# A change to a kernel

A Trainium2 kernel in raw Bass. Each change is traced through the code before it is run; then its result is given, and at the end why.

## The inputs

From the reference program:

~~~python
D_MODEL = 1024
BATCH = 1
SEQ = 512
DEPTH = 2
N_META = 16
N_A_LAYERS = DEPTH // 2
N_B_LAYERS = DEPTH - N_A_LAYERS
NORM_EPS = 1e-6
GDN_QK_HEADS = 8
GDN_V_HEADS = 16
GDN_DK = 128
GDN_DV = 128
GDN_CONV = 4
GDN_CHUNK = 64
GDN_QK_W = GDN_QK_HEADS * GDN_DK
GDN_V_W = GDN_V_HEADS * GDN_DV
GDN_CONV_W = 2 * GDN_QK_W + GDN_V_W
GDN_IN_W = GDN_CONV_W + GDN_V_W + 2 * GDN_V_HEADS
MLA_HEADS = 16
MLA_NOPE = 128
MLA_ROPE = 64
MLA_V = 128
MLA_Q_RANK = 256
MLA_KV_RANK = 128
MLA_QK = MLA_NOPE + MLA_ROPE
MLA_V_W = MLA_HEADS * MLA_V
MLA_IN_W = MLA_Q_RANK + MLA_V_W
ROPE_THETA = 10000.0
Q_BLOCK = 128
DEPTH_2 = 1
CTX_LEN = 256
GRID_W = 64
EPS = 1e-6
MIX_WIDTH = D_MODEL
GLA_WIDTH = MIX_WIDTH // 2
DIFF_WIDTH = MIX_WIDTH - GLA_WIDTH
GLA_HEADS = 4
GLA_DV = GLA_WIDTH // GLA_HEADS
GLA_DK = GLA_DV // 2
GLA_QK = GLA_HEADS * GLA_DK
GLA_GATE_RANK = 16
GLA_GATE_NORM = 16.0
GLA_CHUNK = 64
DIFF_HEADS = 4
DIFF_DV = DIFF_WIDTH // DIFF_HEADS
DIFF_DH = DIFF_DV // 2
def setup_inputs(seed=0):
    out = dict(first_inputs(seed))
    for name, value in second_inputs(seed + 1).items():
        if name != "x":
            out[name + "_2"] = value
    return out
def setup_inputs(seed=0):
    import zlib
    import numpy as np
    out = dict(_drawn_inputs(seed))
    spreads = {}
    factors = {'post_norm': 2.68,
     'gdn_out_norm': 2.867,
     'kv_norm': 4.585,
     'kv_latent_norm': 3.91,
     'mla_q_latent_norm': 8.0,
     'ctx_2': 2.813,
     'b_mod_2': 7.285,
     'norm1_g_2': 8.0,
     'gla_gate_up_2': 3.482,
     'gla_gate_bias_2': 8.0,
     'gla_norm_g_2': 8.0,
     'diff_q_norm_g_2': 8.0,
     'diff_k_norm_g_2': 8.0,
     'diff_lambda_q_2': 64.0,
     'diff_lambda_k_2': 8.0,
     'diff_norm_g_2': 64.0,
     'norm2_g_2': 8.0}
    for name, (base, spread) in spreads.items():
        noise = np.random.default_rng([zlib.crc32(name.encode()), seed]).standard_normal(out[name].shape)
        drawn = base * np.exp(spread * noise) if base else spread * noise
        out[name] = __import__('jax').numpy.asarray(drawn.astype(out[name].dtype))
    for name, factor in factors.items():
        out[name] = (out[name] * factor).astype(out[name].dtype)
    return out
~~~

## The kernel

This version passes the check below. Parts that the changes do not touch are left out, as marked.

~~~python
from contextlib import ExitStack
import concourse.bass as bass
import numpy as np
from concourse import mybir
F32 = mybir.dt.float32
ALU = mybir.AluOpType
ACT = mybir.ActivationFunctionType
AX = mybir.AxisListType
P = 128
D = 1024
KD = D // P
SEQ = 512
N_META = 16
# ... lines 14 to 30 left out
FFN = 2816
KF = FFN // P
# ... lines 33 to 35 left out
SLOT = 2048
# ... lines 37 to 86 left out
MASK_W = (2 * GLA_LV + 1) * 32
# ... lines 88 to 117 left out
REUSED = {
# ... lines 119 to 123 left out
    "lam_s": ("vk_d", 40), "dnx": ("st_d", 40), "drope": ("sqo_d", 0), "dmx": ("sq_d", 8), "da": ("gincl_d", 8),
    "osq": ("dmin_d", 40), "oss_d": ("qk_d", 8), "dmerge": ("nprep", 8), "gabs": ("attn_d", 8),
 "gde": ("invP", 48), "kdd_d": ("invT", 96), "snap_d": ("conv", 32),
    "mo0": ("go0", 32), "mo1": ("go1", 32), "mo2": ("go2", 32), "mo3": ("go3", 32), "mout": ("gout", 8),
# ... lines 128 to 134 stand in the diff
    def __init__(self, eng, sem):
        self.eng, self.sem, self.base, self.n = eng, sem, 0, 0
    def link(self, ins):
# ... lines 138 to 144 left out
def two_blocks(nc, t):
    ctx = ExitStack()
    with ctx:
# ... lines 148 to 153 left out
        hn_all = sb("hn_all", KD * TOK2)
        big = sb("big", KF * SEQ)
        ring = sb("ring", 4 * SLOT)
# ... lines 157 to 160 left out
        scr = sb("scr", SCR_N)
        PS = ctx.enter_context(nc.psum_tensor("PS", [P, 8, 512], F32))
# ... lines 163 to 165 left out
        ident = const("ident")
        ones = const("ones")
        hT = res[:, :].rearrange("p (k n) -> p k n", k=KD)
        hn = hn_all[:, 0:KD * L].rearrange("p (k n) -> p k n", k=KD)
# ... lines 170 to 172 left out
        yq = hn_all[:, 0:KD * SEQ].rearrange("p (k n) -> p k n", k=KD)
        slot = [ring[:, s * SLOT:(s + 1) * SLOT] for s in range(4)]
# ... lines 175 to 196 left out
        rstd0 = scr[:, 12 * D:12 * D + L]
# ... lines 198 to 251 left out
        def beside(i, l, part):
# ... lines 253 to 256 left out
            own = lambda name: [(name, i, 0, 1)]
# ... lines 258 to 314 left out
        def up(name, n):
            return s[name], n + REUSED.get(name, (None, 0))[1] + (name in CREDITED)
# ... lines 317 to 322 left out
        def wslot(k, n, kt=KD):
            return slot[k][:, 0:kt * n].rearrange("p (k n) -> p k n", k=kt)
        act_link = dve_link = None
        block = ctx.enter_context(nc.Block())
        def gemm_out_sp(sp, n, w, free_a, free_b):
# ... lines 328 to 330 left out
            for k in range(4):
                sp.dma_start(wslot(k, P, 16), wv[:, :, k * P:(k + 1) * P]).then_inc(s[n + "o%d" % k], 16)
            for k in range(4):
                sp.wait_ge(*up(n + "out", k + 1))
                sp.dma_start(wslot(k, P, 16), wv[:, :, (4 + k) * P:(5 + k) * P]).then_inc(s[n + "o%d" % k], 16)
# ... lines 336 to 366 left out
        def gemm_out_act(act, n, y, shape, bank, beside=None):
            for m in range(KD):
                b = 2 * (m % 2)
                act.wait_ge(*up(n + "out", m + 1))
                nc.scalar.activation(shape(y[:, m, :]), bank(b), ACT.Copy).then_inc(s[n + "out_ev"], 1)
# ... lines 372 to 379 left out
        def gemm_out_dve(dve, n, gain, y, h, width):
# ... lines 381 to 397 left out
            for m in range(KD):
# ... lines 399 to 401 left out
                nc.vector.tensor_tensor(h[:, m, :], h[:, m, :], gtmp[:, m, 0:width], ALU.add).then_inc(s[n + "res"], 1)
        hx = hT[:, :, N_META:L]
# ... lines 404 to 466 left out
        def mla_sp(sp):
# ... lines 468 to 486 left out
            for p in range(2, PAIRS):
                sp.wait_ge(*up("pj", last_piece(2 * p - 3)))
# ... lines 489 to 492 left out
            for k in range(8):
                if k % 2 == 0 and k < 4:
                    sp.wait_ge(*up("pj", last_piece(13) if k == 0 else len(PIECES)))
                if k >= 4:
                    sp.wait_ge(*up("mout", k - 3))
                sp.dma_start(wslot(k % 4, P, 16), wv[:, :, k * P:(k + 1) * P]).then_inc(s["mo%d" % (k % 4)], 16)
        def mla_pe(pe):
# ... lines 500 to 527 left out
            def piece(h, kind, part=None):
# ... lines 529 to 532 left out
                if n > 1 and part != 1:
                    pe.wait_ge(*up("pev", n - 1))
# ... lines 535 to 556 left out
                ins.then_inc(s["pj"], 1)
# ... lines 558 to 571 left out
            def score(n, q):
                j = n % 2
                if q == 0:
                    pe.wait_ge(*up("ex", order_no(n, 2)))
                elif n > 0:
                    pe.wait_ge(*up("ex", order_no(n - 1, 0 if q == 2 else q)))
# ... lines 578 to 581 left out
                ins.then_inc(s["sc"], 1)
            def turn(n, q):
                pe.wait_ge(*up("pn", order_no(n, q)))
                b = 4 if q % 2 else 5
                if 4 * n + (TILES - 1 - q) >= 2:
                    pe.wait_ge(*up("pt", order_no(n, q) - 2))
                for k in range(q + 1):
                    ins = nc.tensor.transpose(PS[:, b, k * P:(k + 1) * P], pr_b[q][:, N_META + k * P:N_META + (k + 1) * P],
                                              ident)
                for m, at in {3: (), 2: ((2, 384),), 1: ((3, 256), (1, 384)), 0: ((0, 128),)}[q]:
                    ins = nc.tensor.transpose(PS[0:N_META, b, at:at + P], pr_b[m][:, 0:N_META], ident)
                ins.then_inc(s["tr"], 1)
# ... lines 594 to 598 left out
            def early(m, a, b):
                if a == 0:
                    pe.wait_ge(*up("mo%d" % m, 16))
                    if m == 0:
                        pe.wait_ge(*up("pev", len(PIECES)))
                    else:
                        pe.wait_ge(*up("ex", order_no(15, 0)))
                out_rows(m, range(a, b))
            for n in range(MLA_HEADS):
                nxt = n + 1 < MLA_HEADS
                pe.wait_ge(*up("pev", last_piece(n)))
# ... lines 610 to 641 left out
                pe.wait_ge(*up("pt", 4 * n + 4))
# ... lines 643 to 672 left out
        def mla_act(act):
# ... lines 674 to 683 left out
            A(two(lat0), halves(0), ACT.Copy).then_inc(s["lat"], 1)
            A(two(latsq0), halves(0), ACT.Square).then_inc(s["latsq"], 1)
            for k in range(2):
                act.wait_ge(*up("md_mm", 3 + k))
                A(latq[:, k, :], PS[:, 4 + k, :], ACT.Copy).then_inc(s["lat"], 1)
                A(latsqq[:, k, :], PS[:, 4 + k, :], ACT.Square).then_inc(s["latsq"], 1)
            act.wait_ge(*up("krf", 1))
            A(two(krr), halves(2), ACT.Copy).then_inc(s["krr"], 1)
            act.wait_ge(*up("lms", 1))
            A(two(latr0), halves(0), ACT.Ln, bias=eps).then_inc(s["lrl"], 1)
            A(latrq, PS[:, 4, :], ACT.Ln, bias=eps).then_inc(s["lrl"], 1)
            act.wait_ge(*up("lrl", 1))
            A(latr0, latr0, ACT.Exp, scale=-0.5).then_inc(s["lrs"], 1)
            act.wait_ge(*up("lrl", 2))
            A(latrq, latrq, ACT.Exp, scale=-0.5).then_inc(s["lrs"], 1)
            def piece(h, kind):
                p, j = divmod(h, 2)
                act.wait_ge(*up("pj", piece_no(h, kind)))
# ... lines 702 to 715 left out
                ins.then_inc(s["pev"], 1)
            def soft(n, q):
                k = 4 * (n % 2) + q
                act.wait_ge(*up("mx", order_no(n, q)))
                if n > 0:
                    act.wait_ge(*up("tr", 4 * (n - 1) + (4, 3, 2, 3)[q]))
                A(pr_b[q], scores(q), ACT.Exp, bias=nms[:, k:k + 1], scale=MLA_SCALE, accum_out=psum_[:, k:k + 1])\
                    .then_inc(s["ex"], 1)
            def turned(n, q):
                act.wait_ge(*up("tr", order_no(n, q)))
# ... lines 726 to 732 left out
                ins.then_inc(s["pt"], 1)
# ... lines 734 to 766 left out
        def mla_dve(dve):
# ... lines 768 to 789 left out
            def rotate(h):
                dve.wait_ge(*up("pj", piece_no(h, "qr")))
                V.tensor_tensor(qr_b[h % 2], PS[:, 7, :], rope[:, N_META:L], ALU.mult).then_inc(s["pev"], 1)
            def maximum(n, q):
                k = 4 * (n % 2) + q
                dve.wait_ge(*up("sc", order_no(n, q)))
# ... lines 796 to 798 left out
                V.tensor_scalar(nms[:, k:k + 1], nm[:, k:k + 1], -MLA_SCALE, None, ALU.mult).then_inc(s["mx"], 1)
            def normalise(n, q):
                k = 4 * (n % 2) + q
                dve.wait_ge(*up("ex", order_no(n, q)))
                link(V.reciprocal(prec[:, k:k + 1], psum_[:, k:k + 1]))
                V.tensor_scalar(pr_b[q], pr_b[q], prec[:, k:k + 1], None, ALU.mult).then_inc(s["pn"], 1)
# ... lines 805 to 826 left out
        modb = mod[:, :].rearrange("p (t c) -> p t c", c=2)
# ... lines 828 to 831 left out
        MSH1, MSC1, MG1, MSH2, MSC2, MG2 = (KD * k for k in range(6))
# ... lines 833 to 836 left out
        T2 = scr[:, 11264:11264 + TAB2_W - MASK_W]
        acos, asin, starts = T2[:, 0:SEQ], T2[:, SEQ:2 * SEQ], T2[:, 2 * SEQ:2 * SEQ + TOK2]
# ... lines 839 to 865 left out
        Elv = [big[:, 4096 + k * D:4096 + (k + 1) * D] for k in range(2)]
# ... lines 867 to 874 left out
        hid = big[:, :].rearrange("p (k n) -> p k n", k=KF)
        sgb = [scr[:, 12288 + k * SEQ:12288 + (k + 1) * SEQ] for k in range(4)]
        xm2 = hn_all[:, 0:KD * SEQ].rearrange("p (k n) -> p k n", k=KD)
# ... lines 878 to 885 stand in the diff
                    (2848, 256, "dv"), (1024, 256, "gr"), (1280, 256, "gr")]
        IN_TILES = []
        seen = {}
# ... lines 889 to 979 left out
        def b2_sp(sp):
            sp.wait_ge(*up("mout", KD))
            sp.wait_ge(*up("mres", KD))
            def in_slot(n):
                at, w, _ = IN_SLOTS[n]
                sp.dma_start(wslot(n % 4, w), w2v[:, :, at:at + w]).then_inc(s["ii%d" % (n % 4)], 16)
# ... lines 986 to 995 left out
            sp.dma_start(T2, t["tables2"][:, MASK_W:TAB2_W]).then_inc(s["tab2_in"], 16)
            sp.dma_start(masks, t["tables2"][:, 0:MASK_W]).then_inc(s["tab2_in"], 16)
            for n in range(4, len(IN_SLOTS)):
                sp.wait_ge(*up("ti", last_tile[n - 4] + 1))
                in_slot(n)
            wo = t["w_out_2"][0].rearrange("(k p) n -> p k n", p=P)
# ... lines 1002 to 1040 stand in the diff
            for k in range(KD):
                pe.wait_ge(*up("sq2_d", k + 2))
                ins = mm(PS[:, 0, :], const("mean_d"), sq2[:, k, CTX:TOK2], start=(k == 0), stop=(k == KD - 1))
            ins.then_inc(s["ms2"], 1)
            def tile(n, ka, kb):
                sl, kind, m, _ = IN_TILES[n]
                w = wslot(sl % 4, IN_SLOTS[sl][1])
# ... lines 1048 to 1196 left out
            def turn(u):
                pe.wait_ge(*up("da", u + 1))
                if u >= 1:
                    pe.wait_ge(*up("dat", u))
                    pe.wait_ge(*up("doe", u))
                for b in range(6):
                    ins = nc.tensor.transpose(scores128(6)[:, b * P:(b + 1) * P], E_b[u % 2][0][:, b * P:(b + 1) * P], ident)
                ins.then_inc(s["dtr"], 1)
# ... lines 1205 to 1218 left out
            def rows_out(m, ks):
                sl = m // 2
                for k in ks:
                    ins = mm(PS[:, MBANK[m % 4], :], wslot(sl % 2, 256)[:, k, (m % 2) * P:(m % 2 + 1) * P], mix[:, k, :],
                             start=(k == 0), stop=(k == KD - 1))
                if ks[-1] == KD - 1:
                    ins.then_inc(s["wo_mm"], 1)
# ... lines 1226 to 1232 left out
            part = {"tile": tile, "lam": lam, "glog": glog, "diag": diag, "lv_b": lv_b, "ktr": ktr, "gds": gds, "out": out,
                    "gms": gms, "ms": ms, "perm": perm, "score": score, "turn": turn, "value": value,
                    "merge_a": merge_a, "mixed": mixed}
            for x in ORDER:
                part.get(x[0], skip)(*x[1:])
# ... lines 1238 to 1242 left out
                pe.wait_ge(*up("x1_d", m - 3))
                rows_out(m, range(KD))
            for k in range(KD):
# ... lines 1246 to 1283 stand in the diff
            A = nc.scalar.activation
            chain = Chain(act, s["act_chain3"])
            link = chain.link
            for k in range(KD):
                act.wait_ge(*up("mres", k + 1))
                A(sq2[:, k, CTX:TOK2], hx[:, k, :], ACT.Square).then_inc(s["sq2_d"], 1)
# ... lines 1290 to 1293 left out
            for k in range(KD):
                for c in range(2):
                    act.wait_ge(*up("mt_d", 2 * k + c + 1))
                    x = slice(CTX, TOK2) if c == 0 else slice(0, CTX)
                    A(xm[:, k, x], mtmp[:, k, x], ACT.Identity, bias=modb[:, MSH1 + k, c:c + 1]).then_inc(s["xm_d"], 1)
            act.wait_ge(*up("lam_s", 1))
            A(lame, lame, ACT.Exp).then_inc(s["lam_e"], 1)
            def tile(n, ka, kb):
# ... lines 1302 to 1306 left out
                if kind == "dv":
                    if n == DV0:
                        act.wait_ge(*up("gds", 10))
                    ins = A(dv[:, m, idx * 256:(idx + 1) * 256], PS[:, b, 0:256], ACT.Copy)
                elif kind == "gv":
                    ins = A(gv[:, m, idx * 256:(idx + 1) * 256], PS[:, b, 0:256], ACT.Copy)
                elif kind == "gq":
                    ins = A(gq[:, idx, :], PS[:, b, :], ACT.Copy, scale=0.125)
                elif kind == "gr":
                    if n == GR0:
                        act.wait_ge(*up("gfin", 1))
                    ins = A(gr[:, idx, :], PS[:, b, :], ACT.Copy)
                elif kind == "dq":
                    ins = A(dq[:, idx, :], PS[:, b, :], ACT.Copy)
                else:
                    o = down if kind == "down" else (gk if kind == "gk" else dk)[:, idx, :]
                    ins = A(two(o), PS[:, b:b + 2, 0:TOK2 // 2], ACT.Copy)
# ... lines 1324 to 1338 left out
            def ktr(z, part):
                b = pair_bank("ktr", 2 * z + part)
                act.wait_ge(*up("gktr", 2 * z + part + 1))
                act.wait_ge(*up(*(("gds", 5) if z == 1 else ("gscan", 4))))
                A(knat2[:, 6 * part:6 * part + 6, :].rearrange("p (b u) n -> p b (u n)", b=2), PS[:, b:b + 2, 0:3 * P],
                  ACT.Copy).then_inc(s["knat2_d"], 1)
# ... lines 1345 to 1371 left out
            def sq(j):
                if j == 2:
                    act.wait_ge(*up("dnx", 4))
                if j == 3:
                    act.wait_ge(*up("gfin", 1))
# ... lines 1377 to 1401 left out
            def turn(u):
                act.wait_ge(*up("dtr", u + 1))
                if u >= 2:
                    act.wait_ge(*up("dpv", u - 1))
                A(aT_b[u % 2], scores128(6)[:, 0:TOK2], ACT.Copy).then_inc(s["dat"], 1)
            def value(u):
                h, q = divmod(u, 4)
                act.wait_ge(*up("dpv", u + 1))
                A(mix[:, 4 + h, q * P:(q + 1) * P], PS[:, 7, 256:384], ACT.Copy).then_inc(s["doe"], 1)
            def gated():
                act.wait_ge(*up("te", NT_IN))
                A(gr, gr, ACT.Silu).then_inc(s["gsil"], 1)
# ... lines 1414 to 1417 left out
            part = {"tile": tile, "glog": glog, "sig_a": sig_a, "kd_a": kd_a, "ktr": ktr, "lv_a": lv_a, "lv_c": lv_c,
                    "out": out, "gms": gms, "sq": sq, "ln": ln, "soft": soft, "turn": turn, "value": value, "gated": gated,
                    "merge_b": merge_b}
            for x in ORDER:
                part.get(x[0], skip)(*x[1:])
            for k in range(KD):
                act.wait_ge(*up("x1_d", k + 1))
                A(sq3[:, k, :], hx[:, k, :], ACT.Square).then_inc(s["sq3_d"], 1)
            act.wait_ge(*up("ms3", 1))
            link(A(rs3, PS[:, 6, :], ACT.Ln, bias=eps))
            A(rs3, rs3, ACT.Exp, scale=-0.5).then_inc(s["rs3_d"], 1)
# ... lines 1429 to 1444 stand in the diff
            link = chain.link
            TT = V.tensor_tensor
            dve.wait_ge(*up("side_ev", SIDES))
            link(TT(modb, modb, cols("bmod").rearrange("p (t o) -> p t o", o=1).broadcast_to([P, 48, 2]), ALU.add))
            link(V.tensor_scalar(A1, modb[:, MSC1:MSC1 + KD, :], 1.0, None, ALU.add))
            link(V.tensor_scalar(A2, modb[:, MSC2:MSC2 + KD, 0], 1.0, None, ALU.add))
            TT(A1, A1, cols("n1g").rearrange("p (t o) -> p t o", o=1).broadcast_to([P, KD, 2]), ALU.mult)
            TT(A2, A2, cols("n2g"), ALU.mult)
# ... lines 1453 to 1456 left out
            for k in range(KD):
                for c in range(2):
                    x = slice(CTX, TOK2) if c == 0 else slice(0, CTX)
                    src = hx[:, k, :] if c == 0 else ctxT[:, k, :]
# ... lines 1461 to 1463 left out
            link(TT(lamp, lamq, lamk, ALU.mult))
            V.tensor_reduce(lame, lamp, AX.X, ALU.add).then_inc(s["lam_s"], 1)
            def lam():
                dve.wait_ge(*up("lam_mm", 1))
                V.tensor_scalar(nlam, PS[:, pair_bank("lam", 0), 0:1], 0.2, -1.0, ALU.add, ALU.mult).then_inc(s["lam_d"], 1)
            def sig_a(z):
                dve.wait_ge(*up("glog_e", 2 * z + 2))
                link(V.tensor_scalar(Yt[:, z], Y[:, z], -1.0, None, ALU.mult))
                TT(Yt[:, z], Yt[:, z], Y[:, z], ALU.min).then_inc(s["gabs"], 1)
            def sig_b(z):
                dve.wait_ge(*up("gln", z + 1))
                dve.wait_ge(*up("tab2_in", 32))
                link(V.scalar_tensor_tensor(out=Y[:, z], in0=Y[:, z], scalar=0.0, in1=Yt[:, z], op0=ALU.min, op1=ALU.subtract))
                link(V.tensor_scalar(Y[:, z], Y[:, z], 1.0 / 16, None, ALU.mult))
                step = 1 if z == 0 else -1
                for k in range(2):
                    V.tensor_tensor_scan(cum[:, z, k, ::step], starts, Y[:, z, k, ::step], 0.0, ALU.mult, ALU.add)\
                        .then_inc(s["gscan"], 1)
            def kd_a(z):
# ... lines 1483 to 1487 left out
                TT(kdd.rearrange("p k (c n) -> p k c n", n=P), cz[:, :, :, e:e + 1].broadcast_to([P, 2, 6, P]), cz,
                   ALU.subtract).then_inc(s["gde"], 1)
            def kd_b(z):
                dve.wait_ge(*up("gdx", 3 * z + 1))
                TT(kdd, kdd, gk, ALU.mult).then_inc(s["kdd_d"], 1)
                dve.wait_ge(*up("gdx", 3 * z + 3))
                TT(qdec[:, z], qdec[:, z], gq, ALU.mult).then_inc(s["gde"], 1)
# ... lines 1495 to 1499 left out
            def lv_a(n):
# ... lines 1501 to 1508 left out
                TT(E[:, :, :, ki, :], ref, cx[:, :, :, ki, :], ALU.subtract).then_inc(s["gexp_in"], 1)
            def lv_b(n):
# ... lines 1511 to 1513 left out
                TT(E[:, :, :, ki, :], E[:, :, :, ki, :], v(gk[:, :, CTX:TOK2])[:, :, :, ki, :], ALU.mult).then_inc(s["gqk"], 1)
# ... lines 1515 to 1553 left out
            def gms():
                og_ = oG.rearrange("p k n -> p (k n)")
                dve.wait_ge(*up("gla_r", 1))
                V.scalar_tensor_tensor(out=og_, in0=og_, scalar=col("glan"), in1=gsq2, op0=ALU.mult, op1=ALU.mult)\
                    .then_inc(s["gfin"], 1)
            def gated():
                og_ = oG.rearrange("p k n -> p (k n)")
                dve.wait_ge(*up("gsil", 1))
                dve.wait_ge(*up("gfin", 1))
                TT(og_, og_, gr.rearrange("p k n -> p (k n)"), ALU.mult).then_inc(s["mix_d"], 1)
# ... lines 1564 to 1569 left out
            def perm(j):
                for n in (2 * j, 2 * j + 1):
# ... lines 1572 to 1578 left out
                    TT(xs, xs, rtmp, ALU.add).then_inc(s["drope"], 1)
# ... lines 1580 to 1586 left out
            def mixture(u):
# ... lines 1588 to 1593 left out
                link(TT(rr[:, 1:2], rr[:, 1:2], nlam, ALU.mult))
                link(V.tensor_scalar(E_b[u % 2][0], E_b[u % 2][0], rr[:, 0:1], None, ALU.mult))
                V.scalar_tensor_tensor(out=E_b[u % 2][0], in0=E_b[u % 2][1], scalar=rr[:, 1:2], in1=E_b[u % 2][0],
                                       op0=ALU.mult, op1=ALU.add).then_inc(s["da"], 1)
# ... lines 1598 to 1608 left out
            def merge_c(h):
# ... lines 1610 to 1613 left out
                link(TT(osq, osq, keep, ALU.mult))
# ... lines 1615 to 1617 left out
            part = {"lam": lam, "sig_a": sig_a, "sig_b": sig_b, "kd_a": kd_a, "kd_b": kd_b, "lv_a": lv_a, "lv_b": lv_b,
                    "diag": diag, "lv_c": lv_c, "blocks": blocks, "gds": gds, "gms": gms, "gated": gated, "nx": nx, "perm": perm,
                    "soft": soft, "mixture": mixture, "merge_a": merge_a, "merge_b": merge_b, "merge_c": merge_c}
            for x in ORDER:
                part.get(x[0], skip)(*x[1:])
            for m in range(KD):
# ... lines 1624 to 1647 stand in the diff
            sp.dma_start(CT[:, :], t["tables"]).then_inc(s["const_in"], 16)
            sp.dma_start(rows_a, t["gdn_conv_w"][0].rearrange("j (t p) -> (j t) p", p=P)).then_inc(s["vec_in"], 16)
            vec = (("pre0", t["pre_norm"][0:1]), ("pre1", t["pre_norm"][1:2]), ("post0", t["post_norm"][0:1]),
                   ("post1", t["post_norm"][1:2]), ("kvn", t["kv_norm"].rearrange("(o n) -> o n", o=1)),
# ... lines 1652 to 1669 left out
            def qk_weights(i):
                w = wslot(0, 256)
                sp.dma_start(w[:, :, 0:P], w_gdn[:, :, i * P:(i + 1) * P]).then_inc(s["s0"], 16)
                sp.dma_start(w[:, :, P:2 * P], w_gdn[:, :, D + i * P:D + (i + 1) * P]).then_inc(s["s0"], 16)
            def v_weights(i):
                sp.dma_start(wslot(1, 256), w_gdn[:, :, 2 * D + i * 256:2 * D + (i + 1) * 256]).then_inc(s["s1"], 16)
            def z_weights(i):
                sp.dma_start(wslot(2, 256), w_gdn[:, :, GDN_Z + i * 256:GDN_Z + (i + 1) * 256]).then_inc(s["s2"], 16)
            def mod_weights(i, j):
                at = i * 768 + j * 256
                sp.dma_start(wslot(3, 256), w_mod[:, :, at:at + 256]).then_inc(s["wm_in"], 16)
# ... lines 1681 to 1687 left out
            sp.dma_start(spill, res[:, :]).then_inc(s["h_out"], 16)
# ... lines 1689 to 1711 left out
            sp.wait_ge(*up("h_out", 16))
# ... lines 1713 to 1717 left out
        def _(pe):
# ... lines 1719 to 1724 left out
            nc.tensor.transpose(PS[:, 0, P:2 * P], rows_b, ident).then_inc(s["vec_tr"], 1)
# ... lines 1726 to 1744 left out
            pe.wait_ge(*up("hn0", 1))
# ... lines 1746 to 1981 left out
        def _(act):
# ... lines 1983 to 1988 left out
            A(vecs[:, 0:2 * P + 4], PS[:, 0, 0:2 * P + 4], ACT.Copy).then_inc(s["vec_ev"], 1)
# ... lines 1990 to 1992 left out
            for n in range(4):
                b = 2 + 2 * (n % 2)
                act.wait_ge(*up("x_tr", n + 2))
                A(hT[:, :, N_META + n * P:N_META + (n + 1) * P],
                  PS[:, b:b + 2, :].rearrange("p b (k n) -> p (b k) n", n=P), ACT.Copy).then_inc(s["x_ev"], 1)
# ... lines 1998 to 2001 left out
            for n, name in enumerate(("c", "cctx")):
                act.wait_ge(*up("csil_z", 1))
                A(csil[:, n::32], cols(name), ACT.Silu).then_inc(s["c_act"], 1)
            act.wait_ge(*up("ms0", 1))
            act_link(A(two(rstd0), halves(6), ACT.Ln, bias=eps))
            A(rstd0, rstd0, ACT.Exp, scale=-0.5).then_inc(s["rstd0"], 1)
# ... lines 2008 to 2018 left out
            A(GV[:, 0:96], PS[0:C, 0, 0:96], ACT.Copy).then_inc(s["act_g"], 1)
# ... lines 2020 to 2027 left out
            def raw(name, n):
# ... lines 2029 to 2036 left out
                A(pre[c % 2][:, 3 + b * HALF:3 + (b + 1) * HALF], src, ACT.Copy).then_inc(s["side_ev"], 1)
            def silu(c, n):
                act.wait_ge(*up("conv", n * 4 + c + 1))
                A(act6[:, c, :], acc[c % 2], ACT.Silu).then_inc(s["silu"], 1)
# ... lines 2041 to 2045 left out
            def zgate(name, n):
# ... lines 2047 to 2050 left out
                A(act6[:, 4 + int(name[1]), b * HALF:(b + 1) * HALF], src, ACT.Silu).then_inc(s["side_ev"], 1)
# ... lines 2052 to 2067 left out
            def natural(name, n):
# ... lines 2069 to 2071 left out
                A(o, PS[0:C, side_bank(name, n), 0:HC * P], ACT.Copy).then_inc(s["side_ev"], 1)
# ... lines 2073 to 2079 left out
            def mod_row(name, n):
                ready(name, n)
                j = int(name[1])
                A(modrow[:, 256 * j:256 * j + 256], PS[:, side_bank(name, n), 0:256], ACT.Copy).then_inc(s["side_ev"], 1)
            def mod_cols(n):
                ready("mt", n)
                A(mod[:, n * 12:n * 12 + 12], PS[:, side_bank("mt", n), 0:12], ACT.Copy).then_inc(s["side_ev"], 1)
# ... lines 2087 to 2139 left out
            def scan(i):
                n = i + 1
                if n < QK_HEADS:
                    norm_log(0, n)
                    if i == 0:
                        act.wait_ge(*up("h_out", 16))
# ... lines 2146 to 2197 left out
        def _(dve):
# ... lines 2199 to 2206 left out
            dve.wait_ge(*up("rstd0", 1))
# ... lines 2208 to 2210 left out
            ins.then_inc(s["hn0"], 1)
# ... lines 2212 to 2228 left out
            V.tensor_tensor(gx[5], PS[0:C, 1, 0:96], GV[:, 0:96], ALU.subtract).then_inc(s["dve_g"], 1)
# ... lines 2230 to 2284 left out
            def start_inverse(n):
# ... lines 2286 to 2295 left out
                V.tensor_tensor(c12(TUc[:, 0]), ident32, c12(Pc), ALU.subtract).then_inc(s["invT"], 1)
# ... lines 2297 to 2461 left out
~~~

## The check

Each version is built for the chip and then run in the instruction-level simulator with its race detector on. The run must end, and the outputs must be finite and agree with the reference within bounds. A version can fail by a data race, a semaphore race, a deadlock, NaN or inf, wrong values, a read of memory that it has not written, or a refusal by the build. The simulator fills memory that was never written with NaN and refuses most reads of bytes that still belong to an earlier tile. The race detector takes semaphore waits and drains, with what follows from them, as order. Queue order serves between TensorE's matmuls and transposes, except in the row-tile case below; on another engine it does not order a compute instruction's write after an earlier compute instruction's read, whatever the distance. It also counts as data races, when nothing orders them, two engines on one PSUM bank and 32-partition quadrant, reads included; two matmuls from different row tiles of one tiling mode into one bank and quadrant; and two Pool instructions in which different Q7 cores both read or both write the same 16 partitions, the cores being counted from each operand's start partition. A wait on an engine's compute instruction covers its earlier compute instructions. Most reads of SBUF or PSUM bytes last written under another tensor's name are refused, padding included.

## Change 1, to the kernel above

~~~diff
--- before.py
+++ after.py
@@ -128,7 +128,8 @@
     "mout_ev": ("gout_ev", 8), "mo_sq": ("go_sq", 8), "mo_acc": ("go_acc", 8), "mo_ms": ("go_ms", 1),
     "mo_rstd": ("go_rstd", 1), "gla_o": ("sq0_done", 8), "gla_sq": ("x_ev", 5), "gla_ms": ("x_tr", 5),
     "gla_r": ("ms0", 1), "gcopy": ("rev", 16), "gla_l": ("rr", 16), "lam_d": ("csil_z", 1),
-    "gsil": ("h_out", 16), "gfin": ("hn0", 1), "lrl": ("rstd0", 1), "mo_t": ("go_t", 8),
+    "gsil": ("h_out", 16), "gfin": ("hn0", 1), "fs_d": ("mx", 64), "fp_d": ("pn", 64), "fv_d": ("pt", 64), "ft_d": ("tr", 64),
+    "op_d": ("sc", 64), "ov_d": ("ex", 64), "os_d": ("pj", 104), "ot_d": ("pev", 104), "lrl": ("rstd0", 1), "mo_t": ("go_t", 8),
 }
 CREDITED = ("og_d", "hid_d", "xo_d", "xo_tr", "ob_d", "out_st")
 class Chain:
@@ -878,8 +879,34 @@
         sq3 = scr[:, 0:4096].rearrange("p (k n) -> p k n", k=KD)
         mt3 = scr[:, 4096:8192].rearrange("p (k n) -> p k n", k=KD)
         rs3 = scr[:, 8192:8192 + SEQ]
-        xo = [scr[:, 9216 + k * SEQ:9216 + (k + 1) * SEQ] for k in range(2)]
-        ob = [scr[:, 10240 + k * SEQ:10240 + (k + 1) * SEQ] for k in range(2)]
+        QTR = SEQ // 2
+        f_T = [xm2[:, 0:4, QTR:SEQ]] + [scr[:, 3584 + k * D:3584 + (k + 1) * D].rearrange("p (k n) -> p k n", k=4)
+                                        for k in range(3)]
+        f_S = [[scr[:, 6656 + b * 2048 + k * 512:6656 + b * 2048 + (k + 1) * 512].rearrange("p (k n) -> p k n", k=4)
+                for k in range(4)] for b in range(2)]
+        f_slot = [hn_all[:, 4096:6144].rearrange("p (k n) -> p k n", k=KD), wslot(3, 256)]
+        f_buf = [scr[:, b * 1792:(b + 1) * 1792] for b in range(2)]
+        f_p1, f_v, f_w = ([x[:, k * QTR:(k + 1) * QTR] for x in f_buf] for k in range(3))
+        f_g, f_up = ([x[:, k * QTR:(k + 2) * QTR] for x in f_buf] for k in (3, 5))
+        def f_w_of(u):
+            w = f_slot[u % 2]
+            return w[:, 0:4, 0:P], w[:, 4:8, 0:P], w[:, 0:4, P:2 * P], w[:, 4:8, P:2 * P]
+        def f_x(k, n):
+            return xm2[:, 4 * k:4 * k + 4, n * QTR:(n + 1) * QTR]
+        def f_bank(u, q, n=QTR):
+            return PS[:, 4 * (u % 2) + q, 0:n]
+        KH = KF // 2
+        KO = KH * P
+        o_W = [x.rearrange("p (k n) -> p k n", k=KF) for x in (ring[:, 0:4 * KO], scr[:, 0:4 * KO])]
+        o_S = [hn_all[:, k * KO:(k + 1) * KO].rearrange("p (k n) -> p k n", k=KH) for k in range(4)]
+        o_T = [hid[:, 0:KH, QTR:SEQ]] + [scr[:, 10752 + k * 2 * KO:10752 + (k + 1) * 2 * KO].rearrange("p (k n) -> p k n", k=KH)
+                                         for k in range(3)]
+        o_p1, o_v, o_w = (scr[:, 5632 + k * QTR:5632 + (k + 1) * QTR] for k in range(3))
+        xo = [[scr[:, 6400 + (2 * b + k) * SEQ:6400 + (2 * b + k + 1) * SEQ] for k in range(2)] for b in range(2)]
+        ob = [[scr[:, 8448 + (2 * b + k) * SEQ:8448 + (2 * b + k + 1) * SEQ] for k in range(2)] for b in range(2)]
+        def o_w_of(u):
+            w = o_W[u % 2]
+            return w[:, 0:KH, 0:P], w[:, KH:KF, 0:P], w[:, 0:KH, P:2 * P], w[:, KH:KF, P:2 * P]
         w2v = t["w_in_2"][0].rearrange("(k p) n -> p k n", p=P)
         IN_SLOTS = [(1536, 32, "down"), (256, 256, "gk"), (0, 256, "gq"), (512, 256, "gv"), (768, 256, "gv"),
                     (1568, 256, "dq"), (1824, 256, "dq"), (2080, 256, "dk"), (2336, 256, "dk"), (2592, 256, "dv"),
@@ -1002,39 +1029,39 @@
             sp.wait_ge(*up("ti", NT_IN))
             for n in range(2):
                 sp.dma_start(wslot(n, 256), wo[:, :, 256 * n:256 * n + 256]).then_inc(s["wo_in%d" % n], 16)
+            wf = t["w_ffn_in_2"][0].rearrange("(k p) n -> p k n", p=P)
+            def ffn_slot(m, j):
+                for g in range(2):
+                    sp.dma_start(f_slot[j][:, :, g * P:(g + 1) * P],
+                                 wf[:, :, m * P + g * FFN:(m + 1) * P + g * FFN]).then_inc(s["fi%d" % j], 16)
+            for j in range(2):
+                ffn_slot(j, j)
             for n in range(2):
                 sp.wait_ge(*up("wo_mm", 2 * n + 2))
                 sp.dma_start(wslot(n, 256), wo[:, :, 256 * (n + 2):256 * (n + 3)]).then_inc(s["wo_in%d" % n], 16)
-            wf = t["w_ffn_in_2"][0].rearrange("(k p) n -> p k n", p=P)
-            def ffn_slot(m, j):
-                for g in range(2):
-                    sp.dma_start(wslot(2 + j, 256)[:, :, g * P:(g + 1) * P],
-                                 wf[:, :, bass.ds(m * P + g * FFN, P)]).then_inc(s["fi%d" % j], 16)
-            for j in range(2):
-                ffn_slot(j, j)
-            with sp.Fori(0, KF // 2 - 1) as i:
+            wq_ = t["w_ffn_out_2"][0].rearrange("(k p) n -> p k n", p=P)
+            def out_slot(u):
+                sp.dma_start(o_W[u % 2], wq_[:, :, 2 * u * P:2 * (u + 1) * P]).then_inc(s["fo%d" % (u % 2)], 16)
+            for u in range(2, KF):
+                sp.wait_ge(*up("fi_mm", 7 * u - 7))
+                ffn_slot(u, u % 2)
+                if u == 4:
+                    sp.wait_ge(*up("wo_mm", 8))
+                    out_slot(0)
+            sp.wait_ge(*up("hid_d", KF))
+            out_slot(1)
+            ov = t["out"][0].rearrange("(t p) d -> p t d", p=P)
+            def store(m):
+                sp.wait_ge(*up("ob_d", m + 1))
+                sp.dma_start(ov[:, :, m * P:(m + 1) * P], ob[m // 2 % 2][m % 2].rearrange("p (t n) -> p t n", t=4))\
+                    .then_inc(s["out_st"], 16)
+            for u in range(2):
+                sp.wait_ge(*up("fo_mm", 7 * u + 7))
+                out_slot(u + 2)
                 for j in range(2):
-                    sp.wait_ge(*up("fi_mm", i * 4 + 2 * j + 2))
-                    ffn_slot(i * 2 + 2 + j, j)
-            wq_ = t["w_ffn_out_2"][0].rearrange("(k p) n -> p k n", p=P)
-            def out_slot(m, j):
-                w = ring[:, 2 * SLOT * j:2 * SLOT * j + KF * P].rearrange("p (k n) -> p k n", k=KF)
-                sp.dma_start(w, wq_[:, :, bass.ds(m * P, P)]).then_inc(s["fo%d" % j], 16)
-            sp.wait_ge(*up("wo_mm", 8))
-            out_slot(0, 0)
-            sp.wait_ge(*up("fi_mm", 2 * KF))
-            out_slot(1, 1)
-            ov = t["out"][0].rearrange("(t p) d -> p t d", p=P)
-            def store(m, j):
-                sp.wait_ge(*up("ob_d", m + 1))
-                sp.dma_start(ov[:, :, bass.ds(m * P, P)], ob[j].rearrange("p (t n) -> p t n", t=4)).then_inc(s["out_st"], 16)
-            with sp.Fori(0, KD // 2 - 1) as i:
-                for j in range(2):
-                    sp.wait_ge(*up("fo_mm", i * 2 + j + 1))
-                    out_slot(i * 2 + 2 + j, j)
-                    store(i * 2 + j, j)
-            for j in range(2):
-                store(KD - 2 + j, j)
+                    store(2 * u + j)
+            for m in range(4, KD):
+                store(m)
             sp.wait_ge(*up("out_st", 16 * KD))
         def b2_pe(pe):
             mm = nc.tensor.matmul
@@ -1246,38 +1273,80 @@
                 pe.wait_ge(*up("sq3_d", k + 1))
                 ins = mm(PS[:, 6, :], const("mean_d"), sq3[:, k, :], start=(k == 0), stop=(k == KD - 1))
             ins.then_inc(s["ms3"], 1)
-            def ffn(i, j):
-                pe.wait_ge(*up("fi%d" % j, i * 32 + 32))
-                pe.wait_ge(*up("hid_d", i * 2))
-                for g in range(2):
-                    for k in range(KD):
-                        if j == 0 and g == 0:
+            def ffn(u):
+                G1, G2, U1, U2 = f_w_of(u)
+                S1, S2, S3, S4 = f_S[u % 2]
+                T1, T2, T3, T4 = f_T
+                def product(q, a, b):
+                    for k in range(4):
+                        if u == 0 and a is G1:
                             pe.wait_ge(*up("xm2_d", k + 1))
-                        ins = mm(PS[:, 2 * j + g, :], wslot(2 + j, 256)[:, k, g * P:(g + 1) * P], xm2[:, k, :],
-                                 start=(k == 0), stop=(k == KD - 1))
+                        ins = mm(f_bank(u, q), a[:, k, :], b[:, k, :], start=(k == 0), stop=(k == 3))
                     ins.then_inc(s["fi_mm"], 1)
-            with pe.Fori(0, KF // 2) as i:
-                ffn(i, 0)
-                ffn(i, 1)
-            pe.wait_ge(*up("hid_d", KF))
-            def ffn_out(i, j):
-                pe.wait_ge(*up("fo%d" % j, i * 16 + 16))
-                pe.wait_ge(*up("xo_d", i * 2))
-                w = ring[:, 2 * SLOT * j:2 * SLOT * j + KF * P].rearrange("p (k n) -> p k n", k=KF)
-                for k in range(KF):
-                    ins = mm(PS[:, j, :], w[:, k, :], hid[:, k, :], start=(k == 0), stop=(k == KF - 1))
+                pe.wait_ge(*up("fi%d" % (u % 2), 32 * (u // 2 + 1)))
+                if u >= 2:
+                    pe.wait_ge(*up("fv_d", 7 * u - 7))
+                product(0, G1, f_x(0, 0))
+                if u == 0:
+                    pe.wait_ge(*up("ft_d", 3))
+                pe.wait_ge(*up("fs_d", 4 * u + 3))
+                product(1, S2, T2)
+                product(2, S1, T1)
+                if u == 0:
+                    pe.wait_ge(*up("ft_d", 4))
+                pe.wait_ge(*up("fs_d", 4 * u + 4))
+                product(3, S3, T3)
+                pe.wait_ge(*up("fp_d", u + 1))
+                product(0, G2, f_x(1, 0))
+                pe.wait_ge(*up("fv_d", 7 * u + 1))
+                product(1, S4, f_x(1, 1))
+                pe.wait_ge(*up("fv_d", 7 * u + 2))
+                product(2, U2, T4)
+            for u in range(KF):
+                ffn(u)
+            def out_product(u, q, a, b):
+                for k in range(KH):
+                    ins = mm(PS[:, q, 0:QTR], a[:, k, :], b[:, k, :], start=(k == 0), stop=(k == KH - 1))
                 ins.then_inc(s["fo_mm"], 1)
-            def turn(i, j):
-                pe.wait_ge(*up("xo_d", i * 2 + j + 1))
-                pe.wait_ge(*up("ob_d", i * 2))
+            def turn(m):
+                pe.wait_ge(*up("xo_d", m + 1))
+                if m >= 4:
+                    pe.wait_ge(*up("ob_d", m - 3))
                 for q in range(4):
-                    ins = nc.tensor.transpose(PS[:, 4 + j, q * P:(q + 1) * P], xo[j][:, q * P:(q + 1) * P], ident)
+                    ins = nc.tensor.transpose(PS[:, 4 + m % 4, q * P:(q + 1) * P], xo[m // 2 % 2][m % 2][:, q * P:(q + 1) * P],
+                                              ident)
                 ins.then_inc(s["xo_tr"], 1)
-            with pe.Fori(0, KD // 2) as i:
-                ffn_out(i, 0)
-                ffn_out(i, 1)
-                turn(i, 0)
-                turn(i, 1)
+            pe.wait_ge(*up("hid_d", KF - 1))
+            for u in range(KD // 2):
+                A11, A12, A21, A22 = o_w_of(u)
+                S1, S2, S3, S4 = o_S
+                T1, T2, T3, T4 = o_T
+                pe.wait_ge(*up("fo%d" % (u % 2), 16 * (u // 2 + 1)))
+                if u > 0:
+                    pe.wait_ge(*up("ov_d", 7 * u - 2))
+                out_product(u, 0, A11, hid[:, 0:KH, 0:QTR])
+                if u > 0:
+                    pe.wait_ge(*up("ov_d", 7 * u - 1))
+                else:
+                    pe.wait_ge(*up("hid_d", KF))
+                out_product(u, 1, A12, hid[:, KH:KF, 0:QTR])
+                if u > 0:
+                    turn(2 * u - 2)
+                    turn(2 * u - 1)
+                    pe.wait_ge(*up("ov_d", 7 * u))
+                pe.wait_ge(*up("ot_d", 4 * KH))
+                pe.wait_ge(*up("os_d", 4 * u + 3))
+                out_product(u, 2, S2, T2)
+                out_product(u, 3, S1, T1)
+                pe.wait_ge(*up("op_d", u + 1))
+                out_product(u, 0, S3, T3)
+                pe.wait_ge(*up("os_d", 4 * u + 4))
+                pe.wait_ge(*up("ov_d", 7 * u + 1))
+                out_product(u, 1, S4, hid[:, KH:KF, QTR:SEQ])
+                pe.wait_ge(*up("ov_d", 7 * u + 2))
+                out_product(u, 2, A22, T4)
+            turn(KD - 2)
+            turn(KD - 1)
         def scores128(b):
             return PS[:, b:b + 2, :].rearrange("p b n -> p (b n)")
         def b2_act(act):
@@ -1429,16 +1498,24 @@
             for k in range(KD):
                 act.wait_ge(*up("mt3_d", k + 1))
                 A(xm2[:, k, :], mt3[:, k, :], ACT.Identity, bias=modb[:, MSH2 + k, 0:1]).then_inc(s["xm2_d"], 1)
-            with act.Fori(0, KF // 2) as i:
-                for j in range(2):
-                    act.wait_ge(*up("fi_mm", i * 4 + 2 * j + 1))
-                    act.wait_ge(*up("hid_d", i * 2))
-                    A(sgb[j], PS[:, 2 * j, :], ACT.Silu).then_inc(s["sg_d"], 1)
-            with act.Fori(0, KD // 2) as i:
-                for j in range(2):
-                    act.wait_ge(*up("xo_tr", i * 2 + j + 1))
-                    act.wait_ge(*up("out_st", i * 32))
-                    A(ob[j], PS[:, 4 + j, :], ACT.Copy).then_inc(s["ob_d"], 1)
+            for u in range(KF):
+                b = u % 2
+                act.wait_ge(*up("fi_mm", 7 * u + 1))
+                if u >= 2:
+                    act.wait_ge(*up("hid_d", u - 1))
+                A(f_p1[b], f_bank(u, 0), ACT.Copy).then_inc(s["fp_d"], 1)
+                act.wait_ge(*up("fv_d", 7 * u + 6))
+                A(f_g[b], f_g[b], ACT.Silu).then_inc(s["sg_d"], 1)
+            for u in range(KD // 2):
+                act.wait_ge(*up("fo_mm", 7 * u + 1))
+                if u > 0:
+                    act.wait_ge(*up("ov_d", 7 * u - 5))
+                A(o_p1, PS[:, 0, 0:QTR], ACT.Copy).then_inc(s["op_d"], 1)
+                for m in ([2 * u - 2, 2 * u - 1] if u > 0 else []) + ([6, 7] if u == 3 else []):
+                    act.wait_ge(*up("xo_tr", m + 1))
+                    if m >= 4:
+                        act.wait_ge(*up("out_st", 16 * (m - 3)))
+                    A(ob[m // 2 % 2][m % 2], PS[:, 4 + m % 4, :], ACT.Copy).then_inc(s["ob_d"], 1)
         def b2_dve(dve):
             V = nc.vector
             chain = Chain(dve, s["dve_chain3"])
@@ -1624,24 +1701,107 @@
                 dve.wait_ge(*up("wo_mm", m + 1))
                 V.scalar_tensor_tensor(out=hx[:, m, :], in0=PS[:, MBANK[m % 4], :], scalar=modb[:, MG1 + m, 0:1],
                                        in1=hx[:, m, :], op0=ALU.mult, op1=ALU.add).then_inc(s["x1_d"], 1)
+            def weight_sums(u):
+                G1, G2, U1, U2 = f_w_of(u)
+                S1, S2, S3, S4 = f_S[u % 2]
+                dve.wait_ge(*up("fi%d" % (u % 2), 32 * (u // 2 + 1)))
+                TT(S1, U1, U2, ALU.add).then_inc(s["fs_d"], 1)
+                TT(S3, G1, U1, ALU.subtract)
+                dve.wait_ge(*up("fs_d", 4 * u + 1))
+                TT(S2, S1, G1, ALU.subtract).then_inc(s["fs_d"], 2)
+                dve.wait_ge(*up("fs_d", 4 * u + 3))
+                TT(S4, G2, S2, ALU.subtract).then_inc(s["fs_d"], 1)
+            weight_sums(0)
             dve.wait_ge(*up("rs3_d", 1))
             for k in range(KD):
                 V.scalar_tensor_tensor(out=mt3[:, k, :], in0=hx[:, k, :], scalar=A2[:, k:k + 1], in1=rs3, op0=ALU.mult,
                                        op1=ALU.mult).then_inc(s["mt3_d"], 1)
-            with dve.Fori(0, KF // 2) as i:
-                for j in range(2):
-                    dve.wait_ge(*up("sg_d", i * 2 + j + 1))
-                    dve.wait_ge(*up("fi_mm", i * 4 + 2 * j + 2))
-                    TT(hid[:, bass.ds(i * 2 + j, 1), :], sgb[j].rearrange("p (o n) -> p o n", o=1),
-                       PS[:, 2 * j + 1:2 * j + 2, :], ALU.mult).then_inc(s["hid_d"], 1)
-            with dve.Fori(0, KD // 2) as i:
-                for j in range(2):
-                    dve.wait_ge(*up("fo_mm", i * 2 + j + 1))
-                    dve.wait_ge(*up("xo_tr", i * 2))
-                    V.scalar_tensor_tensor(out=xo[j].rearrange("p (o n) -> p o n", o=1), in0=PS[:, j:j + 1, :],
-                                           scalar=modb[:, bass.ds(i * 2 + (MG2 + j), 1), 0:1],
-                                           in1=hx[:, bass.ds(i * 2 + j, 1), :], op0=ALU.mult, op1=ALU.add)\
-                        .then_inc(s["xo_d"], 1)
+            dve.wait_ge(*up("xm2_d", KD))
+            T1, T2, T3, T4 = f_T
+            TT(T3, f_x(1, 1), T1, ALU.subtract).then_inc(s["ft_d"], 1)
+            dve.wait_ge(*up("ft_d", 1))
+            TT(T1, T1, f_x(0, 0), ALU.subtract).then_inc(s["ft_d"], 1)
+            dve.wait_ge(*up("ft_d", 2))
+            TT(T2, f_x(1, 1), T1, ALU.subtract).then_inc(s["ft_d"], 1)
+            dve.wait_ge(*up("ft_d", 3))
+            TT(T4, f_x(1, 0), T2, ALU.subtract).then_inc(s["ft_d"], 1)
+            for u in range(KF):
+                b = u % 2
+                dve.wait_ge(*up("fp_d", u + 1))
+                dve.wait_ge(*up("fi_mm", 7 * u + 2))
+                TT(f_v[b], f_bank(u, 1), f_p1[b], ALU.add).then_inc(s["fv_d"], 1)
+                dve.wait_ge(*up("fi_mm", 7 * u + 3))
+                dve.wait_ge(*up("fv_d", 7 * u + 1))
+                TT(f_w[b], f_bank(u, 2), f_v[b], ALU.add).then_inc(s["fv_d"], 1)
+                dve.wait_ge(*up("fi_mm", 7 * u + 4))
+                dve.wait_ge(*up("fv_d", 7 * u + 2))
+                TT(f_up[b][:, QTR:SEQ], f_bank(u, 3), f_w[b], ALU.add).then_inc(s["fv_d"], 1)
+                TT(f_v[b], f_bank(u, 3), f_v[b], ALU.add).then_inc(s["fv_d"], 1)
+                if u + 1 < KF:
+                    weight_sums(u + 1)
+                dve.wait_ge(*up("fi_mm", 7 * u + 5))
+                TT(f_g[b][:, 0:QTR], f_bank(u, 0), f_p1[b], ALU.add).then_inc(s["fv_d"], 1)
+                dve.wait_ge(*up("fi_mm", 7 * u + 6))
+                TT(f_g[b][:, QTR:SEQ], f_bank(u, 1), f_w[b], ALU.add).then_inc(s["fv_d"], 1)
+                dve.wait_ge(*up("fi_mm", 7 * u + 7))
+                dve.wait_ge(*up("fv_d", 7 * u + 4))
+                TT(f_up[b][:, 0:QTR], f_bank(u, 2), f_v[b], ALU.add).then_inc(s["fv_d"], 1)
+                dve.wait_ge(*up("fv_d", 7 * u + 7))
+                dve.wait_ge(*up("sg_d", u + 1))
+                TT(hid[:, u, :], f_g[b], f_up[b], ALU.mult).then_inc(s["hid_d"], 1)
+                if u >= KH:
+                    k, n = u - KH, 4 * (u - KH)
+                    T1, T2, T3, T4 = (x[:, k, :] for x in o_T)
+                    h0, h1 = hid[:, u, 0:QTR], hid[:, u, QTR:SEQ]
+                    dve.wait_ge(*up("hid_d", u + 1))
+                    TT(T3, h1, T1, ALU.subtract).then_inc(s["ot_d"], 1)
+                    dve.wait_ge(*up("ot_d", n + 1))
+                    TT(T1, T1, hid[:, k, 0:QTR], ALU.subtract).then_inc(s["ot_d"], 1)
+                    dve.wait_ge(*up("ot_d", n + 2))
+                    TT(T2, h1, T1, ALU.subtract).then_inc(s["ot_d"], 1)
+                    dve.wait_ge(*up("ot_d", n + 3))
+                    TT(T4, h0, T2, ALU.subtract).then_inc(s["ot_d"], 1)
+            def out_sums(u, part):
+                A11, A12, A21, A22 = o_w_of(u)
+                S1, S2, S3, S4 = o_S
+                if part == 0:
+                    dve.wait_ge(*up("fo%d" % (u % 2), 16 * (u // 2 + 1)))
+                    TT(S1, A21, A22, ALU.add).then_inc(s["os_d"], 1)
+                    dve.wait_ge(*up("os_d", 4 * u + 1))
+                    TT(S2, S1, A11, ALU.subtract).then_inc(s["os_d"], 1)
+                    TT(S3, A11, A21, ALU.subtract).then_inc(s["os_d"], 1)
+                else:
+                    dve.wait_ge(*up("os_d", 4 * u + 2))
+                    TT(S4, A12, S2, ALU.subtract).then_inc(s["os_d"], 1)
+            out_sums(0, 0)
+            out_sums(0, 1)
+            for u in range(KD // 2):
+                x0, x1 = xo[u % 2]
+                def sum_(o, q, x, product, own=None):
+                    dve.wait_ge(*up("fo_mm", 7 * u + product))
+                    if own:
+                        dve.wait_ge(*up("ov_d", 7 * u + own))
+                    TT(o, PS[:, q, 0:QTR], x, ALU.add).then_inc(s["ov_d"], 1)
+                def finish(m, x, own):
+                    dve.wait_ge(*up("ov_d", 7 * u + own))
+                    V.scalar_tensor_tensor(out=x, in0=x, scalar=modb[:, MG2 + m, 0:1], in1=hx[:, m, :], op0=ALU.mult,
+                                           op1=ALU.add).then_inc(s["xo_d"], 1)
+                dve.wait_ge(*up("op_d", u + 1))
+                if u >= 2:
+                    dve.wait_ge(*up("xo_tr", 2 * u - 2))
+                sum_(x0[:, 0:QTR], 1, o_p1, 2)
+                sum_(o_v, 2, o_p1, 3)
+                sum_(o_w, 3, o_v, 4, 2)
+                sum_(x1[:, QTR:SEQ], 0, o_w, 5, 3)
+                sum_(o_v, 0, o_v, 5)
+                if u + 1 < KD // 2:
+                    out_sums(u + 1, 0)
+                sum_(x0[:, QTR:SEQ], 1, o_w, 6)
+                finish(2 * u, x0, 6)
+                if u + 1 < KD // 2:
+                    out_sums(u + 1, 1)
+                sum_(x1[:, 0:QTR], 2, o_v, 7, 5)
+                finish(2 * u + 1, x1, 7)
         @block.sync
         def _(sp):
             credit(sp, ["out_st"])
~~~

### Trace

1. Hunks in order.
   - REUSED: eight new names (fs_d, fp_d, fv_d, ft_d, op_d, ov_d, os_d, ot_d) on old semaphores with offsets.
   - Layout: f_T, f_S, f_slot, f_buf, o_W, o_S, o_T, o_p1/o_v/o_w, xo, ob inside scr, hn_all, ring and hid.
   - sp: FFN weights go to f_slot, the first two before the second w_out pair; out weights go in 256-column pieces.
   - pe: seven half-width products per unit, PS banks 4*(u%2)+0..3; the output uses banks 0..3, its transposes banks 4..7.
   - act: copy of product 1, Silu in place, output copies.
   - dve: weight_sums, input sums, recombination, out sums. `weight_sums(0)` stands before the wait on rs3_d.

2. Semaphores. "mx", "pn", "pt", "tr", "sc" and "ex" follow 16 heads times 4 tiles, which is 64. The length of PIECES (104 for pj and pev) is in left-out lines. fs_d per unit gets 1 + 2 + 1 = 4. PE's wait for 4u+3 is met by the increment of S2, and S3 is an earlier DVE instruction, so the wait covers S3 too. fv_d gets 7 per unit. Counts agree.

3. Algebra. Blocks: G1=A11, G2=A12, U1=A21, U2=A22; `f_x(k, n)` is B(k+1)(n+1). S1=U1+U2, S2=S1-G1, S3=G1-U1, S4=G2-S2. T3=B22-B12, T1=B12-B11 in place, T2=B22-T1, T4=B21-T2. f_v = S2T2 + P1; f_w = S1T1 + f_v; up right half = S3T3 + f_w; f_v += S3T3; gate left = P1 + G2·B21; gate right = f_w + S4·B22; up left = f_v + U2·T4. That is the Winograd form with T4's sign turned, so the formula is right.

4. Slots. Each f_slot is 8 x 256 = 2048 columns; hn_all is 8 x 768 = 6144, so 4096:6144 fits behind xm2. Loading waits for `ti` NT_IN. Which other tensors lie in hn_all 4096:6144 at that time is in left-out lines. For u=2 the refill waits fi_mm 7, the end of unit 0; PE's sixth product there waited fs_d 4, so the DVE reads of the slot have ended too. out_slot(0) fills ring 0:5632, below slot 3 at 6144, after wo_mm 8. These close.

5. scr regions: f_buf 0:3584, f_T 3584:6656, f_S[0] 6656:8704 (S1 6656:7168, S2 7168:7680, S3 7680:8192, S4 8192:8704), f_S[1] 8704:10752, o_T 10752:19200. SCR_N is left out. Older names kept in place: sq3 0:4096, mt3 4096:8192, `rs3 = scr[:, 8192:8192 + SEQ]` which is 8192:8704. So f_S[0] overlies the last three mt3 rows and all of rs3. Is every write of f_S[0] after the last use of mt3 and rs3?

6. For u=0, `S1, S2, S3, S4 = f_S[u % 2]` picks f_S[0]. On DVE the order is: eight x1_d residuals, `weight_sums(0)`, `dve.wait_ge(*up("rs3_d", 1))`, then the mt3 loop. weight_sums(0) waits only on fi0 reaching 32 and on its own fs_d. The last line, `TT(S4, G2, S2, ALU.subtract)`, writes scr 8192:8704.
   ACT meanwhile, after sq3, waits ms3 and runs `link(A(rs3, PS[:, 6, :], ACT.Ln, bias=eps))` and `A(rs3, rs3, ACT.Exp, scale=-0.5)` into the same 8192:8704.

7. Could anything order S4 with Ln or Exp? ms3 comes from PE after sq3_d 8, which ACT posts after x1_d 8. x1_d is posted by DVE before weight_sums(0), so that chain orders the residuals, not S4. ACT has no wait on fs_d before rs3. PE's first fs_d wait is in ffn(0), after ms3 on its queue. In the other direction, DVE's wait on rs3_d stands after S4 was issued. The two writes are thus unordered on every schedule: two engines, same SBUF bytes, and ACT also reads them in Exp.

8. Values. The mt3 loop then writes k=5 at 6656:7168, k=6 at 7168:7680, k=7 at 7680:8192, over S1, S2 and S3 before PE has used them; PE's product 2 waits ft_d 3, which follows xm2_d 8 and so all of mt3. No later call recomputes unit 0's sums, since the loop calls weight_sums(u+1). S1..S3 for unit 0 would therefore hold normalised activations, and either S4 holds rstd or rs3 holds a weight sum. Wrong numbers follow as well, in hid rows 0 and what depends on them.

9. f_S later: weight_sums(u+1) writes f_S[(u+1)%2] after fi_mm 7u+4, which covers all seven products of unit u-1. For u=1, f_S[0] is rewritten after fi_mm 11, past unit 0's seventh. Only the first call is misplaced.

10. PSUM in the FFN. Bank 0 of a unit is rewritten after fp_d u+1; bank 1 after fv_d 7u+1; bank 2 after 7u+2; the bank set of unit u waits fv_d 7u-7, the last sum of unit u-2. For u=10 that is 63 = 7*9, right. Unit 1 takes banks 4..7; bank 6 (mean square) was read by ACT before xm2_d, which PE has waited on. f_p1 waits hid_d u-1, after unit u-2's last read. No conflict here.

11. Output part. out_slot(1) covers scr 0:5632 after hid_d 22; DVE had waited fi_mm 7u+7 and sg_d first, so f_buf and f_T are idle. o_S uses hn_all 0:5632, again after the last product. xo 6400:8448 and ob 8448:10496 lie in f_S space that is dead by then. In-place o_T[0] is ordered by ot_d steps: T3 is written first, then T1 rewritten after ot_d n+1. All of this holds.

12. Forecast: the certain fault met first is the unordered pair on scr 8192:8704, S4 on DVE against the rs3 activations on ACT. The overwritten S1..S3 would give wrong values too, but that shows only when the outputs are compared, whereas the race detector meets the unordered writes during the run. The left-out size of scr is the only earlier stop imaginable, and no printed line supports it. A data race is expected.

Verdict before the run: it fails with a data race (chance of passing: 3 in 100).

### Result

The version failed with a data race.

~~~text
RaceCondition: Single-core race (core 0)
WRITE(scr) without proper synchronization with prior op WRITE(scr) which is DVE instruction #1453, but this WRITE is only synchronized with DVE instructions through #1449.
Prior Instruction I-17272 : DVE TensorTensor wait:S[mx]>=67 out=[dt.float32@scr_set+8192:[[19880, 128], [1, 512]]] in=[dt.float32@hn_all_set+5120:[[6144, 128], [256, 4], [1, 128]], dt.float32@scr_set+7168:[[19880, 128], [1, 512]]] op=AluOpType.subtract  update:S[mx]++1
Current Instruction I-14373 : ACT Activation wait:S[ms3]>=1 out=[dt.float32@scr_set+8192:[[19880, 128], [1, 512]]] in=[dt.float32@PS_set+3072:[[4096, 128], [1, 512]], dt.float32@CT_set+2208:[[2214, 128], [1, 1]], 1, 0] func=ActivationFunctionType.Ln  update:S[act_chain3]++1
~~~

## Trying a fix

Steps 6 and 7 found it: DVE #1453 is `S4` (mx>=67 is fs_d 3), unordered with ACT's `Ln` on scr 8192. The sums must follow xm2_d 8. Separately, ACT's `out_st` wait for store 2 (m = 6) can count increments of unordered stores 3 to 5; count stores 0 to 3 together at m = 4.

~~~diff
--- before.py
+++ after.py
@@ -1514,6 +1514,6 @@
                 for m in ([2 * u - 2, 2 * u - 1] if u > 0 else []) + ([6, 7] if u == 3 else []):
                     act.wait_ge(*up("xo_tr", m + 1))
-                    if m >= 4:
-                        act.wait_ge(*up("out_st", 16 * (m - 3)))
+                    if m == 4:
+                        act.wait_ge(*up("out_st", 64))
                     A(ob[m // 2 % 2][m % 2], PS[:, 4 + m % 4, :], ACT.Copy).then_inc(s["ob_d"], 1)
         def b2_dve(dve):
@@ -1712,5 +1712,4 @@
                 dve.wait_ge(*up("fs_d", 4 * u + 3))
                 TT(S4, G2, S2, ALU.subtract).then_inc(s["fs_d"], 1)
-            weight_sums(0)
             dve.wait_ge(*up("rs3_d", 1))
             for k in range(KD):
@@ -1718,4 +1717,5 @@
                                        op1=ALU.mult).then_inc(s["mt3_d"], 1)
             dve.wait_ge(*up("xm2_d", KD))
+            weight_sums(0)
             T1, T2, T3, T4 = f_T
             TT(T3, f_x(1, 1), T1, ALU.subtract).then_inc(s["ft_d"], 1)
~~~

The wait for xm2_d 8 follows both rs3 activations, every mt3 row and its read, so `S1` to `S4` take dead columns and survive until PE reads them. PE still waits fs_d and ft_d, which close no cycle. Stores 0 to 3 need only ob_d 4, so the wait for 64 ends, and store 4 follows it. The remaining risk is left-out counts, such as 104 for pj and pev, and value bounds. Chance of passing: 82 in 100.

The patched version passed the check.

The run passed with both hunks. No run tested the `out_st` hunk alone. On a chip, not run, the patch cures both faults. It gives up overlap: unit 0's sums wait for all of xm2_d, and ACT's m = 4 waits for four stores. "Must" is too strong: `f_S[0]` could instead trade places with `f_S[1]` (8704:10752), if no tensor of the left-out lines is live there.

## Why change 1 failed

By the checker's rule, only waits, drains and what follows from them order two engines. Before the change DVE first wrote mt3 after its wait on rs3_d, and rs3's columns had no writer but ACT in this part.

A chip would be harmed too (not run): the Trainium skill's overview says engines run independently and unsynchronised access to the same memory is a real hazard.

The trace in hindsight. The forecast was right. Steps 5 to 7 decided it, and the named pair is theirs.

Step 4 is loose in "PE's sixth product there waited fs_d 4": the wait on 4u+4 stands before the fourth product, `product(3, S3, T3)`, and so covers the sixth too.

Step 11 is false: "xo 6400:8448 and ob 8448:10496 lie in f_S space". `f_S` starts at 6656, so 6400:6656 is the end of the third `scr` part of `f_T` (5632:6656). PE has finished T4 by then. Its "All of this holds" also passes over `act.wait_ge(*up("out_st", 16 * (m - 3)))`: at m = 6 the stores 2 to 5 may be in flight together on that one semaphore. The Trainium skill's page on DMA says that such a count can be filled by the early engine completions of later DMAs, so 48 does not show that store 2 is done with its buffer. An uncounted increment is safe when it is ordered after the wait or after the counted increments; those of stores 3 to 5 are ordered after neither. The first run stopped before that point. The patched version counts stores 0 to 3 together at m = 4, and store 4 needs ob_d 5, which ACT posts after that wait.

The overwritten S1 to S3 of step 8 are absent from the patched version, whose unit 0 sums follow the last read of mt3.

The message's `scr` row of 19880 holds 19200, settling step 5's doubt. Step 2 left PIECES and step 4 the older `hn_all` tensors unseen; both parts stand unchanged in the patched version, which passed.

To carry over. When a change hoists a precomputation above a wait, compare the byte range of its first buffer with every older name of that scratch still to be written or read, and find the wait that orders the two engines.
